# A change to a kernel

A Trainium2 kernel in raw Bass. Each change is traced through the code before it is run; then its result is given, and at the end why.

## The inputs

From the reference program:

~~~python
D_MODEL = 1024
BATCH = 1
SEQ = 256
DEPTH = 2
N_HEADS = 8
HEAD_DIM = 128
N_KV_HEADS = 2
Q_PER_KV = N_HEADS // N_KV_HEADS
ATTN_WIDTH = N_HEADS * HEAD_DIM
KV_WIDTH = N_KV_HEADS * HEAD_DIM
IDX_HEADS = 8
IDX_DIM = 64
TOPK_MAX = 256
Q_BLOCK = 128
ROPE_THETA = 500000.0
ROPE_FRACTION = 4
SSD_EXPAND = 2
SSD_INNER = SSD_EXPAND * D_MODEL
SSD_HEAD_DIM = 64
SSD_HEADS = SSD_INNER // SSD_HEAD_DIM
SSD_GROUPS = 4
SSD_HEADS_PER_GROUP = SSD_HEADS // SSD_GROUPS
SSD_STATE = 128
SSD_CONV = 4
SSD_CHUNK = 128
SSD_CONV_DIM = SSD_INNER + 2 * SSD_GROUPS * SSD_STATE
FFN_DIM = 2816
FFN_CONV = 3
NORM_EPS = 1e-6
IN_SPLITS = (ATTN_WIDTH, KV_WIDTH, KV_WIDTH, IDX_HEADS * IDX_DIM, IDX_DIM, IDX_HEADS,
             SSD_INNER, SSD_CONV_DIM, SSD_HEADS, D_MODEL, D_MODEL)
IN_COLS = (ATTN_WIDTH + 2 * KV_WIDTH + IDX_HEADS * IDX_DIM + IDX_DIM + IDX_HEADS
           + SSD_INNER + SSD_CONV_DIM + SSD_HEADS + 2 * D_MODEL)
GRID_W = 64
CTX_LEN = 256
HEAD_DIM_2 = 64
def setup_inputs(seed=0):
    out = dict(first_inputs(seed))
    for name, value in second_inputs(seed + 1).items():
        if name != "x":
            out[name + "_2"] = value
    return out
def setup_inputs(seed=0):
    import zlib
    import numpy as np
    out = dict(_drawn_inputs(seed))
    spreads = {}
    factors = {'ffn_conv_b': 2.752,
     'norm_mix_2': 2.781,
     'mla_q_norm_2': 5.552,
     'mla_kv_norm_2': 2.765,
     'gqa_q_norm_2': 8.0,
     'gqa_k_norm_2': 7.544,
     'na_rpb_2': 8.0,
     'moe_b_rg_2': 5.751,
     'moe_b_re_2': 5.723}
    for name, (base, spread) in spreads.items():
        noise = np.random.default_rng([zlib.crc32(name.encode()), seed]).standard_normal(out[name].shape)
        drawn = base * np.exp(spread * noise) if base else spread * noise
        out[name] = __import__('jax').numpy.asarray(drawn.astype(out[name].dtype))
    for name, factor in factors.items():
        out[name] = (out[name] * factor).astype(out[name].dtype)
    return out
~~~

## The kernel

This version passes the check below. Parts that the changes do not touch are left out, as marked.

~~~python
from contextlib import ExitStack
import numpy as np
import concourse.bass as bass
from concourse import mybir
F32 = mybir.dt.float32
U32 = mybir.dt.uint32
ALU = mybir.AluOpType
ACT = mybir.ActivationFunctionType
AX = mybir.AxisListType
P = 128
D = 1024
KD = D // P
SEQ = 256
TT = SEQ // P
# ... lines 15 to 17 left out
HEADS, HD, KVH = 8, 128, 2
IH, IDM = 8, 64
TOPK = min(256, SEQ // 4)
INNER, SHD, SHEADS, GROUPS, STATE = 2048, 64, 32, 4, 128
# ... lines 22 to 34 left out
HA, NOPE, ROPE, VA, QL, KVL = 8, 64, 32, 64, 384, 256
HB, KVB, HD2 = 8, 2, 64
HC = 16
NT2 = 4
GRID_W, WIN_R, WIN_C = 64, 8, 16
EXPERTS, EG, NGR, DE = 32, 8, 4, 512
CAP = 128
# ... lines 42 to 55 left out
PR = {}
# ... lines 57 to 92 left out
    rows = SEQ // GRID_W
# ... lines 94 to 101 left out
    where, cols, at = {}, [], 0
# ... lines 103 to 105 left out
        cols.append(np.ascontiguousarray(a, dtype=np.float32).reshape(P, w))
        at += w
    return np.concatenate(cols, 1), where
CONST, CONST_AT = shape_constants()
class Signal:
    def __init__(self, ctx, nc, name):
        self.sem = ctx.enter_context(nc.semaphore(name))
        self.name = name
        self.count = 0
    def mark(self, ins, by=1):
        self.count += by
        return (self, self.count)
class Buf:
    def __init__(self, t):
        self.t = t
        self.free = []
class Turn:
    def __init__(self, bufs):
        self.bufs = bufs
        self.n = 0
    def next(self):
        b = self.bufs[self.n % len(self.bufs)]
        self.n += 1
        return b
# ... lines 130 to 138 left out
def pipeline(parts, depth, aside=(), every=1):
# ... lines 140 to 152 left out
    for _ in aside:
        pass
RING = 5
class Core:
    def __init__(self, nc, ctx, A, name="", like=None, slots=None):
        self.nc, self.ctx, self.A = nc, ctx, A
# ... lines 159 to 163 left out
        self.plan, self.landings, self.taken, self.spread = [], {}, 0, []
        self.rest = []
        if like is None:
            self.waited, self.names = {}, [0]
            self.begin()
            self.slots = [ctx.enter_context(nc.sbuf_tensor(f"wslot{i}", [P, 4096], F32)) for i in range(RING)]
            self.banks = Turn([Buf(ctx.enter_context(nc.psum_tensor(f"bank{i}", [P, 512], F32))) for i in range(8)])
# ... lines 171 to 177 left out
    def sb(self, name, shape, dt=F32, ctx=None):
        self.names[0] += 1
        return (ctx or self.ctx).enter_context(self.nc.sbuf_tensor(f"{name}_{self.names[0]}", shape, dt))
    def turn(self, ctx, name, n, shape, dt=F32):
        return Turn([Buf(self.sb(f"{name}{i}", shape, dt, ctx)) for i in range(n)])
    def begin(self):
        self.stretch = self.nc.Block()
        self.block = self.stretch.__enter__()
# ... lines 186 to 193 left out
        at, shape = CONST_AT[name]
# ... lines 195 to 210 left out
        for due in self.due(eng, (sig, sig.count) if sig.count else None, *deps):
# ... lines 212 to 214 left out
        for _ in range(len(self.rest) if most is None else min(most, len(self.rest))):
# ... lines 216 to 220 left out
        marks = [(s, s.count) for s in [self.pe, self.dve, self.act, self.pool] + self.moved.bufs if s.count]
        self.settled = marks
        @self.block.tensor
        def _(e):
            for due in self.due(e, *marks):
                e.wait_ge(*due)
        @self.block.vector
        def _(e):
            for due in self.due(e, *marks):
                e.wait_ge(*due)
        @self.block.scalar
        def _(e):
            for due in self.due(e, *marks):
                e.wait_ge(*due)
        @self.block.gpsimd
        def _(e):
            for due in self.due(e, *marks):
                e.wait_ge(*due)
# ... lines 239 to 281 left out
        _, kc, n, _, _, _ = parts[0]
# ... lines 283 to 320 left out
    def tokens_out(self, tiles, xT, n_tiles, deps, use, cols=None):
        banks = [self.banks.next() for _ in range(n_tiles)]
        done = [None] * n_tiles
# ... lines 324 to 344 left out
    def features_out(self, key, xT, width, deps, use, extra=None):
        i, w, landed = self.take(key)
        kc, n = w.shape[1], w.shape[2]
        mark = None
# ... lines 349 to 364 left out
        junk, st = ctx_bufs
# ... lines 366 to 377 left out
        def _(v):
            for due in self.due(v, self.m1):
                v.wait_ge(*due)
            self.m2 = self.dve.mark(v.reciprocal(s.t[:, 2:3], s.t[:, 1:2]).then_inc(self.dve.sem, 1))
# ... lines 382 to 385 left out
        def _(v):
            for due in self.due(v, m, *deps):
                v.wait_ge(*due)
            self.m3 = self.dve.mark(v.tensor_scalar(dst, src, inv, None, ALU.mult).then_inc(self.dve.sem, 1))
        s.free = [self.m3]
# ... lines 391 to 403 left out
        b.free = [use(b.t, m)]
# ... lines 405 to 408 left out
            def _(act):
                for due in self.due(act, *deps):
                    act.wait_ge(*due)
                self.mc = self.act.mark(act.activation(dst, src, ACT.Copy).then_inc(self.act.sem, 1))
        else:
            @self.block.vector
            def _(v):
                for due in self.due(v, *deps):
                    v.wait_ge(*due)
                self.mc = self.dve.mark(v.tensor_copy(dst, src).then_inc(self.dve.sem, 1))
        return self.mc
    def rope(self, w, src, dst, cos, sin, interleaved, *deps):
        h, rot = src.shape[1], src.shape[2]
        a, b = w["ropea"].next(), w["ropeb"].next()
        at = a.t[:, 0:h * rot].rearrange("p (h r) -> p h r", h=h)
# ... lines 424 to 430 left out
        (s1, s2), (b1, b2), (n1, n2) = halves(src), halves(bt), halves(sinb)
        @self.block.vector
        def _(v):
            for due in self.due(v, *deps, *a.free, *b.free):
                v.wait_ge(*due)
            self.dve.mark(v.tensor_tensor(at, src, cosb, ALU.mult).then_inc(self.dve.sem, 1))
            self.dve.mark(v.tensor_tensor(b1, s2, n1, ALU.mult).then_inc(self.dve.sem, 1))
            for due in self.due(v, self.dve.mark(v.tensor_tensor(b2, s1, n2, ALU.mult).then_inc(self.dve.sem, 1))):
                v.wait_ge(*due)
# ... lines 440 to 451 stand in the diff
                pe.wait_ge(*due)
            self.ma = self.pe.mark(pe.matmul(b.t[:, 0:nk], q, k, start=True, stop=True).then_inc(self.pe.sem, 1))
        ready = self.ma
        b.free = None
        yield
        s, st = w["prob"].next(), w["stat"].next()
# ... lines 458 to 530 stand in the diff
        w["junk"] = K.turn(ctx, "junk", 1, [P, width])
    if rows:
        w["xn"] = K.turn(ctx, "xn", rows, [P, D])
# ... lines 534 to 536 left out
def plan_first(K, l):
    A = K.A
# ... lines 539 to 547 left out
        K.plan_tile(("ga", l, n), win, 0, KD, COL["ga"] + 512 * n, 512)
# ... lines 549 to 574 left out
def rows_to_hT(K, w, x, tiles, hT, scale_cols, shift_cols, deps):
    out = []
    for t in tiles:
        xn = w["xn"].next()
        m = K.norm_rows(w, x(t), xn.t[:, :], D, *deps, *xn.free)
        for h in range(2):
            def use(bank, mk):
                for j in range(4):
                    k = 4 * h + j
                    dst, src = hT[:, k, t * P:(t + 1) * P], bank[:, j * P:(j + 1) * P]
                    @K.block.vector
                    def _(v):
                        for due in K.due(v, mk, *deps):
                            v.wait_ge(*due)
                        if shift_cols is None:
                            K.mh = K.dve.mark(v.tensor_scalar(dst, src, scale_cols(k, t), None, ALU.mult).then_inc(K.dve.sem, 1))
# ... lines 591 to 597 left out
    return out
def first_attention(K, l, hT, hdeps, acc):
    block = K.block
# ... lines 601 to 608 stand in the diff
        vt = K.sb("vt", [P, TT, KVH * HD], ctx=ctx)
        qiT = K.sb("qiT", [P, IH // 2, SEQ], ctx=ctx)
        kiT = K.sb("kiT", [P, SEQ], ctx=ctx)
        wi = K.sb("wi", [P, TT, IH], ctx=ctx)
        score = K.sb("score", [P, TT, SEQ], ctx=ctx)
        left = K.sb("left", [P, TT, SEQ], ctx=ctx)
        top8 = K.sb("top8", [P, TT, 8], ctx=ctx)
        oT = K.sb("oT", [P, HEADS, SEQ], ctx=ctx)
        gate = K.sb("gate", [P, TT, D], ctx=ctx)
        relu = K.turn(ctx, "relu", 2, [P, SEQ])
        xT = lambda k, t: hT[:, k, t * P:(t + 1) * P]
        ready = []
        def rotated(heads, cos, sin, rot, width, put, extra=None):
            def use(t, bank, mk):
                b = tok.next()
                c = K.copy(1, b.t[:, 0:bank.shape[1]], bank, mk, *b.free)
                d3 = b.t[:, 0:heads * width].rearrange("p (h d) -> p h d", h=heads)[:, :, 0:rot]
                m = K.rope(w, d3, d3, K.c(cos)[:, t, :], K.c(sin)[:, t, :], False, mk, c)
                b.free = [put(t, b.t, m)]
# ... lines 628 to 638 stand in the diff
            return put
        def put_kv(t, rows, m):
            mv = K.copy(1, vt[:, t, :], rows[:, 256:512], m)
            def use(bank, mk):
                mm = K.copy(0, kT[:, :, t * P:(t + 1) * P], bank[:, 0:256].rearrange("p (h t) -> p h t", h=2), mk)
                ready.append(mm)
                return mm
            ready.append(mv)
            last = K.transposed([rows[:, h * P:(h + 1) * P] for h in range(2)], use, m)[0]
            put_kv.also = mv
            return last
        def use_kv(t, bank, mk):
# ... lines 651 to 654 left out
            last = put_kv(t, b.t, m)
# ... lines 656 to 658 left out
        def use_ki(t, bank, mk):
# ... lines 660 to 665 left out
            def use(bk, mk2):
                mm = K.copy(0, kiT[:, t * P:(t + 1) * P], bk[:, 0:P], mk2)
                scored.append(mm)
                return mm
            scored.append(c2)
# ... lines 671 to 678 stand in the diff
        for t in range(TT):
            for h in range(IH):
                b = K.banks.next()
                r = relu.next()
                p0 = 64 * (h % 2)
                @block.tensor
                def _(pe):
                    for due in K.due(pe, *scored, *b.free):
                        pe.wait_ge(*due)
                    K.mx = K.pe.mark(pe.matmul(b.t[:, 0:SEQ], qiT[p0:p0 + 64, h // 2, t * P:(t + 1) * P],
                                               kiT[p0:p0 + 64, :], start=True, stop=True).then_inc(K.pe.sem, 1))
                @block.scalar
                def _(act):
                    for due in K.due(act, K.mx, *r.free):
                        act.wait_ge(*due)
                    K.my = K.act.mark(act.activation(r.t[:, :], b.t[:, 0:SEQ], ACT.Relu).then_inc(K.act.sem, 1))
# ... lines 695 to 718 left out
        for r8 in range(TOPK // 8):
            for t in range(TT):
                src = score if r8 == 0 else left
                @block.vector
                def _(v):
# ... lines 724 to 727 left out
                    last[t] = K.dve.mark(v.match_replace(left[:, t, :], top8[:, t, :], src[:, t, :], TAKEN).then_inc(K.dve.sem, 1))
        for t in range(TT):
            @block.vector
            def _(v):
                for due in K.due(v, last[t]):
                    v.wait_ge(*due)
                m = K.dve.mark(v.tensor_scalar(score[:, t, :], left[:, t, :], TAKEN * 0.5, NEG, ALU.is_gt, ALU.mult).then_inc(K.dve.sem, 1))
# ... lines 735 to 751 stand in the diff
                def _(v):
                    for due in K.due(v, mk, gm[n, t]):
# ... lines 754 to 759 left out
def first_ssd(K, l, hT, hdeps, acc, cols, rows, silu_c, modrows):
    block = K.block
    with ExitStack() as ctx:
# ... lines 763 to 768 left out
        xT = lambda k, t: hT[:, k, t * P:(t + 1) * P]
# ... lines 770 to 808 left out
            def _(act):
                for due in K.due(act, K.mf, (K.dve, K.dve.count)):
                    act.wait_ge(*due)
                K.me = K.act.mark(act.activation(d(W3), d(CS), ACT.Ln).then_inc(K.act.sem, 1))
# ... lines 813 to 852 left out
            def _(v):
                for due in K.due(v, K.me):
                    v.wait_ge(*due)
                K.md = K.dve.mark(v.tensor_tensor(d(W2), d(W2), d(DTV), ALU.mult).then_inc(K.dve.sem, 1))
# ... lines 857 to 904 left out
        sets = Turn([Buf({n: K.sb(f"{n}{i}", shape, ctx=ctx) for n, shape in (
            ("xs", [P, TT, GW]), ("xdt", [P, TT, GW]), ("zs", [P, TT, GW]), ("brow", [P, STATE]), ("xdec", [P, GW]),
            ("cbT", [P, TT, P]))}) for i in range(2)])
# ... lines 908 to 943 left out
                        def _(v):
                            K.mv = K.dve.mark(v.tensor_tensor(hv(xdec[:, :]), hv(bank[:, :]), per_head(t, W2), ALU.mult).then_inc(K.dve.sem, 1))
# ... lines 946 to 955 left out
            def _(pe):
                for due in K.due(pe, K.mb, xm["dec"], *b.free):
                    pe.wait_ge(*due)
                K.mp = K.pe.mark(pe.matmul(b.t[:, :], brow[:, :], xdec[:, :], start=True, stop=True).then_inc(K.pe.sem, 1))
# ... lines 960 to 1084 left out
        pipeline([group(g) for g in range(GROUPS)], 2, beside())
# ... lines 1086 to 1100 left out
def project_residual(K, ctx, src, keys, x, use=None):
    sT = K.sb("mergedT", [P, KD, SEQ], ctx=ctx)
    ready = []
# ... lines 1104 to 1115 left out
            def _(v):
                for due in K.due(v, mk):
                    v.wait_ge(*due)
                K.mg = K.dve.mark(v.tensor_tensor(part, part, bank, ALU.add).then_inc(K.dve.sem, 1))
# ... lines 1120 to 1122 left out
    def __init__(self, K, l, ctx, silu_c, modrows):
        self.K, self.l, self.silu_c, self.modrows = K, l, silu_c, modrows
        self.acc = K.turn(ctx, "ada", 2, [P, 512])
        self.row = K.turn(ctx, "adarow", 1, [1, 512])
    def weigh(self, j):
        pending = []
        for _ in self.weighing(j, pending):
# ... lines 1130 to 1137 left out
        K = self.K
# ... lines 1139 to 1165 left out
        K = self.K
# ... lines 1167 to 1176 left out
            def _(g):
                src = K.A["b_ada_2"][self.l, 512 * j:512 * j + 512]
                K.mb = K.move(g, r.t[:, :], src.partition_broadcast(1), *r.free)
            @K.block.vector
            def _(v):
                for due in K.due(v, K.mp, K.mb):
                    v.wait_ge(*due)
                K.mv = K.dve.mark(v.tensor_tensor(r.t[:, :], b.t[0:1, :], r.t[:, :], ALU.add).then_inc(K.dve.sem, 1))
            b.free = [K.mv]
            @K.block.gpsimd
            def _(g):
                dst = self.modrows[self.l, j // 2, s:s + 1, 512 * (j % 2):512 * (j % 2) + 512]
                K.ms = K.move(g, dst, r.t[:, :], K.mv)
# ... lines 1190 to 1192 left out
    block = K.block
# ... lines 1194 to 1199 left out
        hdeps = rows_to_hT(K, w, lambda t: x[:, t, :], range(TT), hT, lambda k, t: cols("norm_ffn", k), None,
                           [(K.dve, K.dve.count)])
        done = []
# ... lines 1203 to 1207 left out
            def _(v):
                for due in K.due(v, *pd.free):
                    v.wait_ge(*due)
                K.ms = K.dve.mark(v.memset(pd.t[:, 0:FCONV - 1], 0.0).then_inc(K.dve.sem, 1))
# ... lines 1212 to 1267 left out
    A, block = K.A, K.block
    with ExitStack() as ctx:
        hT = K.sb("h1T", [P, KD, SEQ], ctx=ctx)
# ... lines 1271 to 1274 left out
        def _(g):
            K.pm = [K.move(g, colt[:, :], A["cols1"]), K.move(g, rowt[:, :], A["rows"].partition_broadcast(P))]
            K.pc = K.move(g, silu[:, :], A["cols2"][:, PD["c"]:PD["c"] + 2 * KD])
        @block.scalar
        def _(act):
            for due in K.due(act, K.pc):
                act.wait_ge(*due)
            K.ml = K.act.mark(act.activation(silu[:, :], silu[:, :], ACT.Silu).then_inc(K.act.sem, 1))
        silu_c = (silu, K.ml)
        deps = list(xdeps) + K.pm
# ... lines 1285 to 1302 left out
def plan_second(K, l):
    A = K.A
# ... lines 1305 to 1318 left out
            K.plan_tile(("na", n), A["na_w_in_2"][0], 0, KD, 512 * n, 512)
# ... lines 1320 to 1326 left out
    block = K.block
    rows = K.sb("modr", [2 * 2 * KD, P], ctx=tmp)
    shift, gain = both[:, 0], both[:, 1]
    @block.gpsimd
    def _(g):
        src = modrows[l, MSH1:MSC1 + 1].rearrange("j s (k p) -> (j s k) p", p=P)
        K.pm = K.move(g, rows[:, :], src, *K.settled)
# ... lines 1334 to 1350 left out
def add_gated(K, ctx, x_of, keys, xT, tiles, rows, deps):
    tmp = K.turn(ctx, "gated", 2, [P, 512])
    for n, key in enumerate(keys):
        def use(i, bank, mk):
# ... lines 1355 to 1358 left out
            def _(v):
                for due in K.due(v, mk, *tm.free, *deps):
                    v.wait_ge(*due)
                m = K.dve.mark(v.tensor_tensor(tm.t[:, :], bank, rows(t)[:, 512 * n:512 * n + 512], ALU.mult).then_inc(K.dve.sem, 1))
# ... lines 1363 to 1365 left out
            tm.free = [K.mg]
            return K.mg
        K.tokens_out([key], lambda k, i: xT(k, tiles[i]), len(tiles), deps, use)
# ... lines 1369 to 1385 stand in the diff
            def use(t, bank, mk):
                b = tok.next()
                c = K.copy(1, b.t[:, 0:bank.shape[1]], bank, mk, *b.free)
# ... lines 1389 to 1399 left out
                def put(bk, mk2):
# ... lines 1401 to 1408 left out
                    return K.mv
                b.free = [K.transposed([b.t[:, j * P:(j + 1) * P] for j in range(width // P)], put, m)[0], *extra]
                return c
# ... lines 1412 to 1423 stand in the diff
                b = tok.next()
                m = c = K.copy(1, b.t[:, :], bank, mk, *b.free)
# ... lines 1426 to 1432 stand in the diff
            def use_kv(t, bank, mk):
                b = tok.next()
                rows = b.t[:, :].rearrange("p (h d) -> p h d", h=4)
                src = bank.rearrange("p (h d) -> p h d", h=4)
                c = K.copy(1, rows[:, :, 0:NOPE], src[:, :, 0:NOPE], mk, *b.free)
# ... lines 1438 to 1464 stand in the diff
        kk = K.turn(ctx, "kk", 2, [P, 2, 2, HD2])
        qT = K.sb("qbT", [P, HB // 2, NT2 * P], ctx=ctx)
        kT = K.sb("kbT", [P, KVB, NT2 * P], ctx=ctx)
        vb = K.sb("vb", [P, NT2, KVB, HD2], ctx=ctx)
        xT = lambda k, t: hT[:, k, t * P:(t + 1) * P]
        ready = []
        state = {"free": []}
        def head_norm(rows, heads, norm, t, *deps):
# ... lines 1473 to 1475 left out
            def _(v):
                for due in K.due(v, *deps, *state["free"]):
                    v.wait_ge(*due)
                m = K.dve.mark(v.tensor_tensor(s3, rows, rows, ALU.mult).then_inc(K.dve.sem, 1))
# ... lines 1480 to 1483 left out
            def _(act):
                for due in K.due(act, K.mv):
                    act.wait_ge(*due)
                K.ml = K.act.mark(act.activation(sm[:, 8:8 + heads], sm[:, 0:heads], ACT.Sqrt, bias=K.eps[:, 0:1],
                                                 scale=1.0 / HD2).then_inc(K.act.sem, 1))
            @block.vector
            def _(v):
                for due in K.due(v, K.ml):
                    v.wait_ge(*due)
                m = K.dve.mark(v.reciprocal(sm[:, 0:heads], sm[:, 8:8 + heads]).then_inc(K.dve.sem, 1))
# ... lines 1494 to 1499 left out
                K.mv = K.dve.mark(v.tensor_tensor(
                    rows, rows, rowt[:, PR[norm]:PR[norm] + HD2].unsqueeze(1).broadcast_to([P, heads, HD2]), ALU.mult).then_inc(K.dve.sem, 1))
# ... lines 1502 to 1505 left out
            return m
        def use_q(t, bank, mk):
            b = tok.next()
# ... lines 1509 to 1517 stand in the diff
        def use_kv(t, bank, mk):
            b, kd = tok.next(), kk.next()
            c = K.copy(1, b.t[:, 0:256], bank, mk, *b.free)
# ... lines 1521 to 1525 left out
            def put(bk, mk2):
                mm = K.copy(0, kT[:, :, t * P:(t + 1) * P], bk[:, 0:256].rearrange("p (h t) -> p h t", h=2), mk2)
                ready.append(mm)
                return mm
            ready.append(mv)
            b.free = [m2, mv]
# ... lines 1532 to 1547 stand in the diff
    rows_n = SEQ // GRID_W
    span_c = 2 * WIN_C - 1
    K.windows = K.nc.dram_tensor("bias_windows", [GRID_W, HC, SPAN_R, GRID_W], F32).ap()
    @K.block.gpsimd
    def _(g):
        K.spread = []
# ... lines 1554 to 1556 left out
            K.spread.append(K.move(g, K.windows[c], src))
def neighbourhood_attention(K, hT, hdeps, oT):
    block = K.block
# ... lines 1560 to 1629 stand in the diff
    xg = K.turn(ctx, "xg", 3, [CAP, D])
    xgT = K.turn(ctx, "xgT", 2, [P, KD, CAP])
    gs = K.turn(ctx, "gs", 2, [P, DE // P, CAP])
# ... lines 1633 to 1645 left out
    def widen(b):
        x, mk = got[b]
        xt = xgT.next()
        per = 512 // CAP
        ready = []
# ... lines 1651 to 1665 left out
        x.free = [K.mp]
# ... lines 1667 to 1681 left out
        xt.free = [K.mp]
# ... lines 1683 to 1687 left out
        def _(act):
            for due in K.due(act, mg, *g_.free):
                act.wait_ge(*due)
            K.ml = K.act.mark(act.activation(flat(g_), bg.t[:, 0:n], ACT.Silu).then_inc(K.act.sem, 1))
        bg.free = [K.ml]
        @block.vector
        def _(v):
            for due in K.due(v, K.ml, mu, *a_.free):
                v.wait_ge(*due)
            K.mv = K.dve.mark(v.tensor_tensor(flat(a_), flat(g_), bu.t[:, 0:n], ALU.mult).then_inc(K.dve.sem, 1))
        bu.free = g_.free = [K.mv]
# ... lines 1699 to 1703 left out
        ms = []
# ... lines 1705 to 1718 left out
        a_.free = [K.mp]
        @block.gpsimd
        def _(g):
            y.free = [K.move(g, y_dram[b * CAP:(b + 1) * CAP, :], y.t[:, :], *ms)]
# ... lines 1723 to 1736 left out
        X = K.apart(ctx, f"further{l}", 3)
# ... lines 1738 to 1747 left out
        for bank in K.banks.bufs:
            bank.free = []
def moe(K, l, streams, hT, modrows, rowt, dram):
    block, A = K.block, K.A
# ... lines 1752 to 1827 left out
                def _(g):
                    hstored.append(K.move(g, h_dram[t * P:(t + 1) * P, :], xn.t[:, :], m))
# ... lines 1830 to 2027 left out
            def _(g):
                K.mt = K.move(g, tokidx[:, :], ids_dram.rearrange("(p n) a -> p (n a)", n=nb), *scattered)
# ... lines 2030 to 2040 left out
            def _(g):
                for _, s in streams:
                    gm.append(broadcast_row(g, gate[:, s, :], MG2, s, *K.settled))
# ... lines 2044 to 2073 left out
        row = K.sb("row", [P, D], ctx=ctx)
        @K.block.gpsimd
        def _(g):
            K.ms = K.move(g, row[:, :], row_src.partition_broadcast(P), *K.settled)
# ... lines 2078 to 2082 left out
            def _(v):
                for due in K.due(v, m, rm):
                    v.wait_ge(*due)
                K.mv = K.dve.mark(v.tensor_tensor(dst[:, t, :], xn.t[:, :], row[:, :], ALU.mult).then_inc(K.dve.sem, 1))
            xn.free = [K.mv]
        K.settle()
def second_block(K, x, modrows, out):
    A, block, nc = K.A, K.block, K.nc
    with ExitStack() as ctx:
        hT = K.sb("hT", [P, KD, NT2 * P], ctx=ctx)
# ... lines 2093 to 2096 left out
        def _(g):
            K.pm = [K.move(g, colt[:, :], A["cols2"]), K.move(g, rowt[:, :], A["rows"].partition_broadcast(P)),
                    K.move(g, xc[:, :, :], A["ctx_2"].rearrange("(t p) d -> p t d", p=P))]
# ... lines 2100 to 2106 left out
        for l in range(2):
# ... lines 2108 to 2137 left out
            dram = (nc.dram_tensor(f"slot_tokens{l}", [nb * CAP, 1], U32).ap(),
                    nc.dram_tensor(f"h_rows{l}", [blocks_of(l)[0] * P, D], F32).ap(),
# ... lines 2140 to 2143 left out
        def _(g):
            for due in K.due(g, K.move(g, out.rearrange("(t p) d -> p t d", p=P), x[:, :, :], *K.settled)):
                g.wait_ge(*due)
# ... lines 2147 to 2158 left out
    rows = [f(i[n]).reshape(-1) for n in ("ssd_dt_bias", "ssd_a_log", "ssd_d", "gqa_q_norm_2", "gqa_k_norm_2")]
# ... lines 2160 to 2174 left out
        K = Core(nc, ctx, A)
# ... lines 2176 to 2183 left out
        def _(g):
            K.pm = [K.move(g, K.const[:, :], A["constants"]),
                    K.move(g, x[:, :, :], A["x"].rearrange("(t p) d -> p t d", p=P))]
        @K.block.vector
        def _(v):
            K.pm.append(K.dve.mark(v.memset(K.eps[:, :], EPS).then_inc(K.dve.sem, 1)))
# ... lines 2190 to 2212 left out
~~~

## The check

Each version is built for the chip and then run in the instruction-level simulator with its race detector on. The run must end, and the outputs must be finite and agree with the reference within bounds. A version can fail by a data race, a semaphore race, a deadlock, NaN or inf, wrong values, a read of memory that it has not written, or a refusal by the build. The simulator fills memory that was never written with NaN and refuses most reads of bytes that still belong to an earlier tile.

## Change 1, to the kernel above

~~~diff
--- before.py
+++ after.py
@@ -440,12 +440,10 @@
             self.mr = self.dve.mark(v.tensor_tensor(dst, at, bt, ALU.add).then_inc(self.dve.sem, 1))
         a.free = b.free = [self.mr]
         return self.mr
-    def attend(self, w, q, k, values, nk, scale, bias, out, deps):
-        self_ = self
+    def attend(self, w, q, k, values, nk, bias, first, put, deps):
         b = self.banks.next()
         kt = nk // P
         dv = values[0].shape[1]
-        po = out.start_partition if not callable(out.start_partition) else out.start_partition()
         @self.block.tensor
         def _(pe):
             for due in self.due(pe, *deps, *b.free):
@@ -458,73 +456,91 @@
         st.free, stfree = [], st.free
         @self.block.vector
         def _(v):
-            for due in self.due(v, ready, *stfree, *s.free, *deps):
+            for due in self.due(v, ready, *stfree, *deps):
                 v.wait_ge(*due)
             if bias is not None:
-                m = self.dve.mark(v.scalar_tensor_tensor(out=s.t[:, 0:nk], in0=b.t[:, 0:nk], scalar=scale,
-                                                         in1=bias, op0=ALU.mult, op1=ALU.add).then_inc(self.dve.sem, 1))
-                b.free = [m]
-                for due in self.due(v, m):
-                    v.wait_ge(*due)
-                self.ma = self.dve.mark(v.tensor_reduce(st.t[:, 0:1], s.t[:, 0:nk], AX.X, ALU.max, negate=True).then_inc(self.dve.sem, 1))
-            else:
-                self.ma = self.dve.mark(v.tensor_reduce(st.t[:, 0:1], b.t[:, 0:nk], AX.X, ALU.max, negate=True).then_inc(self.dve.sem, 1))
-                if scale != 1.0:
-                    for due in self.due(v, self.ma):
-                        v.wait_ge(*due)
-                    self.ma = self.dve.mark(v.tensor_scalar(st.t[:, 0:1], st.t[:, 0:1], scale, None, ALU.mult).then_inc(self.dve.sem, 1))
+                for due in self.due(v, self.dve.mark(v.tensor_tensor(b.t[:, first:nk], b.t[:, first:nk], bias, ALU.add)
+                                                     .then_inc(self.dve.sem, 1))):
+                    v.wait_ge(*due)
+            self.ma = self.dve.mark(v.tensor_reduce(st.t[:, 0:1], b.t[:, 0:nk], AX.X, ALU.max, negate=True)
+                                    .then_inc(self.dve.sem, 1))
         top = self.ma
         @self.block.scalar
         def _(act):
             for due in self.due(act, top, *s.free):
                 act.wait_ge(*due)
-            src = s.t[:, 0:nk] if bias is not None else b.t[:, 0:nk]
-            self.ma = self.act.mark(act.activation(s.t[:, 0:nk], src, ACT.Exp, bias=st.t[:, 0:1],
-                                                   scale=1.0 if bias is not None else scale,
+            self.ma = self.act.mark(act.activation(s.t[:, 0:nk], b.t[:, 0:nk], ACT.Exp, bias=st.t[:, 0:1],
                                                    accum_out=st.t[:, 1:2]).then_inc(self.act.sem, 1))
-        if bias is None:
-            b.free = [self.ma]
+        b.free = [self.ma]
         exps = self.ma
         yield
-        @self.block.vector
-        def _(v):
-            for due in self.due(v, exps):
-                v.wait_ge(*due)
-            for due in self.due(v, self.dve.mark(v.reciprocal(st.t[:, 2:3], st.t[:, 1:2]).then_inc(self.dve.sem, 1))):
-                v.wait_ge(*due)
-            self.ma = self.dve.mark(v.tensor_scalar(s.t[:, 0:nk], s.t[:, 0:nk], st.t[:, 2:3], None, ALU.mult).then_inc(self.dve.sem, 1))
-        st.free = [self.ma]
+        yield
         b2 = self.banks.next()
-        probs = self.ma
         @self.block.tensor
         def _(pe):
-            for due in self.due(pe, probs, *b2.free):
+            for due in self.due(pe, exps, *b2.free):
                 pe.wait_ge(*due)
             for i in range(kt):
                 ins = pe.transpose(b2.t[:, i * P:(i + 1) * P], s.t[:, i * P:(i + 1) * P], self.ident)
             self.ma = self.pe.mark(ins.then_inc(self.pe.sem, 1))
         turned = s.free = [self.ma]
         b2.free = None
+        pt = w["probT"].next()
+        w["turns"] += 1
+        m = self.copy(w["turns"] % 2 if w["share"] == 2 else 1, pt.t[:, 0:nk], b2.t[:, 0:nk], *turned, *pt.free)
+        b2.free = [m]
+        @self.block.vector
+        def _(v):
+            for due in self.due(v, exps):
+                v.wait_ge(*due)
+            self.ma = self.dve.mark(v.reciprocal(st.t[:, 2:3], st.t[:, 1:2]).then_inc(self.dve.sem, 1))
+        inverse = self.ma
         yield
-        pt = w["probT"].next()
-        m = self.copy(1, pt.t[:, 0:nk], b2.t[:, 0:nk], *turned, *pt.free)
-        b2.free = [m]
+        yield
         b3 = self.banks.next()
         @self.block.tensor
         def _(pe):
             for due in self.due(pe, m, *b3.free):
                 pe.wait_ge(*due)
             for i in range(kt):
-                ins = pe.matmul(b3.t[po:po + dv, 0:P], values[i], pt.t[:, i * P:(i + 1) * P],
-                                start=(i == 0), stop=(i == kt - 1))
+                ins = pe.matmul(b3.t[:, 0:dv], pt.t[:, i * P:(i + 1) * P], values[i], start=(i == 0), stop=(i == kt - 1))
             self.ma = self.pe.mark(ins.then_inc(self.pe.sem, 1))
         pt.free = [self.ma]
         summed = self.ma
-        b3.free = None
+        row, dst = put.rows()
+        @self.block.vector
+        def _(v):
+            for due in self.due(v, summed, inverse, *row.free):
+                v.wait_ge(*due)
+            self.ma = self.dve.mark(v.tensor_scalar(dst, b3.t[:, 0:dv], st.t[:, 2:3], None, ALU.mult)
+                                    .then_inc(self.dve.sem, 1))
+        scaled = self.ma
+        st.free = b3.free = [scaled]
         yield
-        m = self.copy(0, out, b3.t[po:po + dv, 0:P], summed)
-        b3.free = [m]
-        w["done"].append(m)
+        put.finished(scaled)
+class HeadRows:
+    def __init__(self, K, bufs, oT, first, t, per, width, done):
+        self.K, self.bufs, self.oT, self.first, self.t = K, bufs, oT, first, t
+        self.per, self.width, self.done = per, width, done
+        self.taken, self.marks, self.sets = 0, [], []
+    def rows(self):
+        if self.taken % self.per == 0:
+            self.sets.append(self.bufs.next())
+        at = self.width * (self.taken % self.per)
+        self.taken += 1
+        return self.sets[-1], self.sets[-1].t[:, at:at + self.width]
+    def finished(self, mark):
+        K = self.K
+        self.marks.append(mark)
+        if len(self.marks) % self.per:
+            return
+        row, n, t = self.sets.pop(0), self.per * self.width // P, self.t
+        at = self.first + (len(self.marks) // self.per - 1) * n
+        def use(bank, mk):
+            return K.copy(0, self.oT[:, at:at + n, t * P:(t + 1) * P], bank[:, 0:n * P].rearrange("p (h t) -> p h t", h=n), mk)
+        turned, copied = K.transposed([row.t[:, j * P:(j + 1) * P] for j in range(n)], use, *self.marks)
+        row.free = [turned]
+        self.done.append(copied)
 def work_buffers(K, ctx, width=D, rows=2):
     w = {"stat": K.turn(ctx, "stat", 12, [P, 4])}
     if width:
@@ -601,8 +617,10 @@
     with ExitStack() as ctx:
         w = work_buffers(K, ctx, 0, 0)
         w["ropea"], w["ropeb"] = (K.turn(ctx, n, 2, [P, 256]) for n in ("ropea", "ropeb"))
-        w["prob"] = K.turn(ctx, "prob", 6, [P, SEQ])
-        w["probT"] = K.turn(ctx, "probT", 5, [P, SEQ])
+        w["prob"] = K.turn(ctx, "prob", 5, [P, SEQ])
+        w["probT"] = K.turn(ctx, "probT", 4, [P, SEQ])
+        w["turns"], w["share"] = 0, 2
+        orow = K.turn(ctx, "orow", 2, [P, 4 * HD])
         tok = K.turn(ctx, "tok", 4, [P, 512])
         qT = K.sb("qT", [P, HEADS, SEQ], ctx=ctx)
         kT = K.sb("kT", [P, KVH, SEQ], ctx=ctx)
@@ -628,11 +646,17 @@
                 return c
             return use
         scored = []
-        def put_heads(dst, first, ready=ready):
+        def put_heads(dst, first, ready=ready, scale=1.0):
             def put(t, rows, m):
                 def use(bank, mk):
-                    mm = K.copy(0, dst[:, first:first + 4, t * P:(t + 1) * P],
-                                bank[:, 0:512].rearrange("p (h t) -> p h t", h=4), mk)
+                    @block.vector
+                    def _(v):
+                        for due in K.due(v, mk):
+                            v.wait_ge(*due)
+                        K.mc = K.dve.mark(v.tensor_scalar(dst[:, first:first + 4, t * P:(t + 1) * P],
+                                                          bank[:, 0:512].rearrange("p (h t) -> p h t", h=4), scale, None,
+                                                          ALU.mult).then_inc(K.dve.sem, 1))
+                    mm = K.mc
                     ready.append(mm)
                     return mm
                 return K.transposed([rows[:, h * P:(h + 1) * P] for h in range(4)], use, m)[0]
@@ -671,8 +695,7 @@
             b.free = [K.transposed([b.t[:, 0:128]], use, m2)[0]]
             return c2
         K.tokens_later(("kiwi", l), xT, TT, hdeps, use_ki)
-        qs = rotated(4, "cosa", "sina", HD // 4, HD, put_heads(qT, 0)), rotated(4, "cosa", "sina", HD // 4, HD,
-                                                                               put_heads(qT, 4))
+        qs = [rotated(4, "cosa", "sina", HD // 4, HD, put_heads(qT, 4 * n, ready, HD ** -0.5)) for n in range(2)]
         K.tokens_later(("q", l, 0), xT, TT, hdeps, qs[0])
         K.flush()
         last = [None, None]
@@ -735,17 +758,17 @@
                 for due in K.due(v, m):
                     v.wait_ge(*due)
                 last[t] = K.dve.mark(v.tensor_tensor(score[:, t, :], score[:, t, :], K.c("causal")[:, t, :], ALU.add).then_inc(K.dve.sem, 1))
-        w["done"] = []
+        attended = []
         jobs = []
-        for h in range(HEADS):
-            g = h // (HEADS // KVH)
-            for t in range(TT):
-                nk = (t + 1) * P
+        for t in range(TT):
+            nk = (t + 1) * P
+            rows = HeadRows(K, orow, oT, 0, t, 4, HD, attended)
+            for h in range(HEADS):
+                g = h // (HEADS // KVH)
                 jobs.append(K.attend(w, qT[:, h, t * P:(t + 1) * P], kT[:, g, 0:nk],
-                                     [vt[:, i, g * HD:(g + 1) * HD] for i in range(t + 1)], nk, HD ** -0.5,
-                                     score[:, t, 0:nk], oT[:, h, t * P:(t + 1) * P], [last[t], *ready]))
-        pipeline(jobs, 6, K.tokens_steps(("ga", l, 1), xT, TT, hdeps, use_gate(1)), 3)
-        attended = list(w["done"])
+                                     [vt[:, i, g * HD:(g + 1) * HD] for i in range(t + 1)], nk,
+                                     score[:, t, 0:nk], 0, rows, [last[t], *ready]))
+        pipeline(jobs, 7, K.tokens_steps(("ga", l, 1), xT, TT, hdeps, use_gate(1)), 3)
         for n in range(2):
             def use(t, bank, mk):
                 @block.vector
@@ -1369,17 +1392,17 @@
 def latent_attention(K, ctx0, hT, hdeps, oT, cols):
     block = K.block
     with ExitStack() as ctx:
-        w = work_buffers(K, ctx, 384, 0)
-        w["ropea"], w["ropeb"] = (K.turn(ctx, n, 1, [P, 128]) for n in ("ropea", "ropeb"))
-        w["prob"] = K.turn(ctx, "prob", 3, [P, 512])
-        w["probT"] = K.turn(ctx, "probT", 2, [P, 512])
-        tok = K.turn(ctx, "tok", 3, [P, 384])
-        cqT = K.sb("cqT", [P, QL // P, NT2 * P], ctx=ctx)
-        ckvT = K.sb("ckvT", [P, KVL // P, NT2 * P], ctx=ctx)
-        kr = K.sb("kr", [P, NT2, ROPE], ctx=ctx)
+        w = work_buffers(K, ctx, 0, 0)
         qT = K.sb("qaT", [NOPE + ROPE, HA, NT2 * P], ctx=ctx)
         kT = K.sb("kaT", [NOPE + ROPE, HA, NT2 * P], ctx=ctx)
         va = K.sb("va", [P, NT2, HA, VA], ctx=ctx)
+        early = ExitStack()
+        w["junk"] = K.turn(early, "junk", 1, [P, 384])
+        w["ropea"], w["ropeb"] = (K.turn(early, n, 1, [P, 128]) for n in ("ropea", "ropeb"))
+        tok = K.turn(early, "tok", 4, [P, 384])
+        cqT = K.sb("cqT", [P, QL // P, NT2 * P], ctx=early)
+        ckvT = K.sb("ckvT", [P, KVL // P, NT2 * P], ctx=early)
+        kr = K.sb("kr", [P, NT2, ROPE], ctx=early)
         xT = lambda k, t: hT[:, k, t * P:(t + 1) * P]
         ready, low = [], []
         def use_low(width, norm, dst):
@@ -1412,12 +1435,17 @@
             return use
         K.tokens_out([("cq",)], xT, NT2, hdeps, use_low(QL, "q_norm", cqT))
         K.tokens_out([("ckv",)], xT, NT2, hdeps, use_low(KVL, "kv_norm", ckvT))
-        def put_heads(dst, n, t, rows, *ms):
+        def put_heads(dst, n, t, rows, scale, *ms):
             def put(bank, mk):
-                mm = K.copy(1, dst[:, 4 * n:4 * n + 4, t * P:(t + 1) * P],
-                            bank[0:96, :].rearrange("p (h t) -> p h t", h=4), mk)
-                ready.append(mm)
-                return mm
+                @block.scalar
+                def _(act):
+                    for due in K.due(act, mk):
+                        act.wait_ge(*due)
+                    K.mc = K.act.mark(act.activation(dst[:, 4 * n:4 * n + 4, t * P:(t + 1) * P],
+                                                     bank[0:96, :].rearrange("p (h t) -> p h t", h=4), ACT.Copy, scale=scale)
+                                      .then_inc(K.act.sem, 1))
+                ready.append(K.mc)
+                return K.mc
             return K.transposed([rows[:, 96 * h:96 * h + 96] for h in range(4)], put, *ms)[0]
         for n in range(2):
             def use_q(t, bank, mk):
@@ -1426,7 +1454,7 @@
                 if t >= 2:
                     part = b.t[:, :].rearrange("p (h d) -> p h d", h=4)[:, :, NOPE:96]
                     m = K.rope(w, part, part, K.c("cos2a")[:, t - 2, :], K.c("sin2a")[:, t - 2, :], True, c)
-                b.free = [put_heads(qT, n, t, b.t, m)]
+                b.free = [put_heads(qT, n, t, b.t, (NOPE + ROPE) ** -0.5, m)]
                 return c
             K.tokens_out([("qup", n)], lambda k, t: cqT[:, k, t * P:(t + 1) * P], NT2, low, use_q)
         for n in range(2):
@@ -1438,27 +1466,35 @@
                 mv = K.copy(1, va[:, t, 4 * n:4 * n + 4, :], src[:, :, NOPE:P], mk)
                 m = K.copy(0, rows[:, :, NOPE:96], kr[:, t:t + 1, :].broadcast_to([P, 4, ROPE]), *low, *b.free)
                 ready.append(mv)
-                b.free = [put_heads(kT, n, t, b.t, m, c)]
+                b.free = [put_heads(kT, n, t, b.t, 1.0, m, c)]
                 return mv
             K.tokens_out([("kvup", n)], lambda k, t: ckvT[:, k, t * P:(t + 1) * P], NT2, low, use_kv)
-        w["done"] = []
+        early.close()
+        w["prob"] = K.turn(ctx, "prob", 4, [P, 512])
+        w["probT"] = K.turn(ctx, "probT", 3, [P, 512])
+        w["turns"], w["share"] = 0, 2
+        orow = K.turn(ctx, "orow", 2, [P, 4 * VA])
+        for b in w["prob"].bufs + w["probT"].bufs + orow.bufs:
+            b.free = [(K.pe, K.pe.count), (K.act, K.act.count), (K.dve, K.dve.count)]
+        done = []
         jobs = []
-        for h in range(HA):
-            for t in range(NT2):
-                nk = 256 if t < 2 else 512
-                p0 = 64 * (h % 2)
+        for t in range(NT2):
+            nk = 256 if t < 2 else 512
+            rows = HeadRows(K, orow, oT, 0, t, 4, VA, done)
+            for h in range(HA):
                 jobs.append(K.attend(w, qT[:, h, t * P:(t + 1) * P], kT[:, h, 0:nk],
-                                     [va[:, i, h, :] for i in range(nk // P)], nk, (NOPE + ROPE) ** -0.5, None,
-                                     oT[p0:p0 + 64, h // 2, t * P:(t + 1) * P], ready))
-        pipeline(jobs, 3)
+                                     [va[:, i, h, :] for i in range(nk // P)], nk, None, 0, rows, ready))
+        pipeline(jobs, 7)
         K.settle()
 def grouped_attention(K, hT, hdeps, oT, rowt):
     block = K.block
     with ExitStack() as ctx:
         w = work_buffers(K, ctx, 0, 0)
         w["ropea"], w["ropeb"] = (K.turn(ctx, n, 1, [P, 512]) for n in ("ropea", "ropeb"))
-        w["prob"] = K.turn(ctx, "prob", 3, [P, 512])
-        w["probT"] = K.turn(ctx, "probT", 2, [P, 512])
+        w["prob"] = K.turn(ctx, "prob", 4, [P, 512])
+        w["probT"] = K.turn(ctx, "probT", 3, [P, 512])
+        w["turns"], w["share"] = 0, 2
+        orow = K.turn(ctx, "orow", 2, [P, 4 * HD2])
         sq = K.sb("sq", [P, 512], ctx=ctx)
         sm = K.sb("sm", [P, 16], ctx=ctx)
         tok = K.turn(ctx, "tok", 3, [P, 512])
@@ -1509,9 +1545,14 @@
             c = K.copy(1, b.t[:, :], bank, mk, *b.free)
             m = head_norm(b.t[:, :].rearrange("p (h d) -> p h d", h=HB), HB, "gq_norm", t, c)
             def put(bk, mk2):
-                mm = K.copy(0, qT[:, :, t * P:(t + 1) * P], bk[:, :].rearrange("p (h t) -> p h t", h=4), mk2)
-                ready.append(mm)
-                return mm
+                @block.vector
+                def _(v):
+                    for due in K.due(v, mk2):
+                        v.wait_ge(*due)
+                    K.mc = K.dve.mark(v.tensor_scalar(qT[:, :, t * P:(t + 1) * P], bk[:, :].rearrange("p (h t) -> p h t", h=4),
+                                                      HD2 ** -0.5, None, ALU.mult).then_inc(K.dve.sem, 1))
+                ready.append(K.mc)
+                return K.mc
             b.free = [K.transposed([b.t[:, j * P:(j + 1) * P] for j in range(4)], put, m)[0]]
             return c
         K.tokens_out([("gq",)], xT, NT2, hdeps, use_q)
@@ -1532,16 +1573,16 @@
             kd.free = [K.transposed([kd.t[:, g, :, :].rearrange("p a d -> p (a d)") for g in range(2)], put, m2)[0]]
             return c
         K.tokens_out([("gkv",)], xT, NT2, hdeps, use_kv)
-        w["done"] = []
+        done = []
         jobs = []
-        for h in range(HB):
-            for t in range(NT2):
-                nk = 256 if t < 2 else 512
+        for t in range(NT2):
+            nk = 256 if t < 2 else 512
+            rows = HeadRows(K, orow, oT, 4, t, 4, HD2, done)
+            for h in range(HB):
                 p0, g = 64 * (h % 2), h // (HB // KVB)
                 jobs.append(K.attend(w, qT[p0:p0 + 64, h // 2, t * P:(t + 1) * P], kT[p0:p0 + 64, g, 0:nk],
-                                     [vb[:, i, g, :] for i in range(nk // P)], nk, HD2 ** -0.5, None,
-                                     oT[p0:p0 + 64, 4 + h // 2, t * P:(t + 1) * P], ready))
-        pipeline(jobs, 3)
+                                     [vb[:, i, g, :] for i in range(nk // P)], nk, None, 0, rows, ready))
+        pipeline(jobs, 7)
         K.settle()
 SPAN_R = 2 * (SEQ // GRID_W) - 1
 def spread_bias(K):
@@ -1560,70 +1601,87 @@
     rows_n = SEQ // GRID_W
     with ExitStack() as ctx:
         w = work_buffers(K, ctx, 0, 0)
-        w["prob"] = K.turn(ctx, "prob", 3, [P, 512])
-        w["probT"] = K.turn(ctx, "probT", 2, [P, 512])
-        tok = K.turn(ctx, "tok", 3, [P, 512])
-        bias = K.turn(ctx, "bias", 3, [P, TT, 512])
+        bias = K.turn(ctx, "bias", 2, [P, 4, TT, SEQ])
         qT = K.sb("qnT", [P, HC // 2, SEQ], ctx=ctx)
         kT = K.sb("knT", [P, HC // 2, NT2 * P], ctx=ctx)
         vn = K.sb("vn", [P, NT2, HC * HD2], ctx=ctx)
-        ready = []
-        for b in bias.bufs:
+        early = ExitStack()
+        tok = K.turn(early, "tok", 4, [P, 512])
+        ready, fetched = [], {}
+        def fetch(n):
+            b, marks = bias.next(), []
+            @block.gpsimd
+            def _(g):
+                for r in range(rows_n):
+                    q0 = GRID_W * (r % 2)
+                    for i in range(4):
+                        marks.append(K.move(g, b.t[q0:q0 + GRID_W, i, r // 2, :].rearrange("p (a b) -> p a b", a=rows_n),
+                                            K.windows[:, 4 * n + i, rows_n - 1 - r:2 * rows_n - 1 - r, :],
+                                            *b.free, *K.settled, *K.spread))
+            fetched[n] = b, marks
+        def add_window(n):
+            b, marks = fetched[n]
             @block.vector
             def _(v):
-                b.free = [K.dve.mark(v.memset(b.t[:, :, 0:SEQ], 0.0).then_inc(K.dve.sem, 1))]
-        def turned(dst, n):
+                for due in K.due(v, *marks):
+                    v.wait_ge(*due)
+                for i in range(4):
+                    K.mv = K.dve.mark(v.tensor_tensor(b.t[:, i, :, :], b.t[:, i, :, :], K.c("window"), ALU.add)
+                                      .then_inc(K.dve.sem, 1))
+            fetched[n] = b, [K.mv]
+        fetch(0)
+        fetch(1)
+        def turned(dst, n, scale):
             def use(i, bank, mk):
                 b = tok.next()
                 c = K.copy(1, b.t[:, :], bank, mk, *b.free)
                 def put(bk, mk2):
-                    mm = K.copy(0, dst[:, 4 * n:4 * n + 4, i * P:(i + 1) * P],
-                                bk[:, :].rearrange("p (h t) -> p h t", h=4), mk2)
-                    ready.append(mm)
-                    return mm
+                    @block.vector
+                    def _(v):
+                        for due in K.due(v, mk2):
+                            v.wait_ge(*due)
+                        K.mc = K.dve.mark(v.tensor_scalar(dst[:, 4 * n:4 * n + 4, i * P:(i + 1) * P],
+                                                          bk[:, :].rearrange("p (h t) -> p h t", h=4), scale, None,
+                                                          ALU.mult).then_inc(K.dve.sem, 1))
+                    ready.append(K.mc)
+                    return K.mc
                 b.free = [K.transposed([b.t[:, j * P:(j + 1) * P] for j in range(4)], put, c)[0]]
                 return c
             return use
         for n in range(2):
-            K.tokens_out([("na", n)], lambda k, t: hT[:, k, (t + 2) * P:(t + 3) * P], TT, hdeps, turned(qT, n))
+            K.tokens_out([("na", n)], lambda k, t: hT[:, k, (t + 2) * P:(t + 3) * P], TT, hdeps, turned(qT, n, HD2 ** -0.5))
         for n in range(2):
-            K.tokens_out([("na", 2 + n)], lambda k, t: hT[:, k, t * P:(t + 1) * P], NT2, hdeps, turned(kT, n))
+            add_window(n)
+            K.tokens_out([("na", 2 + n)], lambda k, t: hT[:, k, t * P:(t + 1) * P], NT2, hdeps, turned(kT, n, 1.0))
         for n in range(2):
             def use_v(t, bank, mk):
                 m = K.copy(1, vn[:, t, 512 * n:512 * n + 512], bank, mk)
                 ready.append(m)
                 return m
             K.tokens_out([("na", 4 + n)], lambda k, t: hT[:, k, t * P:(t + 1) * P], NT2, hdeps, use_v)
-        w["done"] = []
-        def head(h):
-            b = bias.next()
-            marks = []
-            @block.gpsimd
-            def _(g):
-                for r in range(rows_n):
-                    src = K.windows[:, h, rows_n - 1 - r:2 * rows_n - 1 - r, :]
-                    q0 = GRID_W * (r % 2)
-                    dst = b.t[q0:q0 + GRID_W, r // 2, SEQ:2 * SEQ].rearrange("p (a b) -> p a b", a=rows_n)
-                    marks.append(K.move(g, dst, src, *b.free, *K.spread))
-            @block.vector
-            def _(v):
-                for due in K.due(v, *marks):
-                    v.wait_ge(*due)
-                K.mv = K.dve.mark(v.tensor_tensor(b.t[:, :, SEQ:2 * SEQ], b.t[:, :, SEQ:2 * SEQ], K.c("window"), ALU.add).then_inc(K.dve.sem, 1))
-            m = K.mv
+        early.close()
+        w["prob"] = K.turn(ctx, "prob", 4, [P, 512])
+        w["probT"] = K.turn(ctx, "probT", 3, [P, 512])
+        w["turns"], w["share"] = 1, 1
+        orow = [K.turn(ctx, f"orow{t}_", 2, [P, 4 * HD2]) for t in range(TT)]
+        for b in w["prob"].bufs + w["probT"].bufs + orow[0].bufs + orow[1].bufs:
+            b.free = [(K.pe, K.pe.count), (K.act, K.act.count), (K.dve, K.dve.count)]
+        done = []
+        rows = [HeadRows(K, orow[t], oT, 0, t, 4, HD2, done) for t in range(TT)]
+        def head(h, t):
+            n, i = h // 4, h % 4
+            if t == 0 and i == 0 and n >= 2:
+                add_window(n)
+            b, added = fetched[n]
             p0 = 64 * (h % 2)
-            jobs = [K.attend(w, qT[p0:p0 + 64, h // 2, t * P:(t + 1) * P], kT[p0:p0 + 64, h // 2, :],
-                             [vn[:, i, h * HD2:(h + 1) * HD2] for i in range(NT2)], 512, HD2 ** -0.5, b.t[:, t, :],
-                             oT[p0:p0 + 64, h // 2, t * P:(t + 1) * P], [*ready, m]) for t in range(TT)]
-            while jobs:
-                for j in list(jobs):
-                    try:
-                        next(j)
-                    except StopIteration:
-                        jobs.remove(j)
-                yield
-            b.free = [(K.dve, K.dve.count)]
-        pipeline([head(h) for h in range(HC)], 2)
+            yield from K.attend(w, qT[p0:p0 + 64, h // 2, t * P:(t + 1) * P], kT[p0:p0 + 64, h // 2, :],
+                                [vn[:, k, h * HD2:(h + 1) * HD2] for k in range(NT2)], 512, b.t[:, i, t, :], SEQ,
+                                rows[t], [*ready, *added])
+            if t == TT - 1 and i == 3:
+                b.free = [(K.dve, K.dve.count)]
+                if n + 2 < HC // 4:
+                    fetch(n + 2)
+        pipeline([head(h, t) for n in range(HC // 4) for t in range(TT) for h in range(4 * n, 4 * n + 4)], 7)
         K.settle()
 def run_experts(K, ctx, l, blocks, tokidx, routed, h_dram, y_dram):
     block = K.block
~~~

### Trace

1. The hunks in order.
- `attend`: new signature; bias added in place in the score bank; `Exp` reads PSUM; normalisation moved after the value product; an output row in SBUF; more yields.
- `HeadRows`: collects four heads, transposes them, copies them to `oT`.
- `first_attention`: prob 6 to 5, probT 5 to 4, `orow` x2, queries scaled on VectorE, depth 7.
- `latent_attention`: `early` stack closed before prob 4, probT 3 and orow 2; query scale in an `ACT.Copy`.
- `grouped_attention`: the same job form, with scaling on VectorE.
- `neighbourhood_attention`: bias buffers `[P, 4, TT, SEQ]` x2, `fetch`/`add_window`, early tok, two orow turns.

2. Stages of a job: 0 scores; 1 bias, max, exp; 2 empty; 3 transpose, copy, reciprocal; 4 empty; 5 value product and scaling; 6 `put.finished`. The body of `pipeline` is left out; its name, and a depth equal to the seven stages, fit one new job per round. The counts below use that.

3. Is the bias add legal and ordered? `tensor_tensor(b.t[:, first:nk], b.t[:, first:nk], bias, ALU.add)` has one PSUM input and one SBUF input and writes fp32, which the Trainium skill's PSUM page allows. It waits for `ready` (matmul) and `deps`. The reduce waits for the add's own mark, `Exp` waits for `top`, and the next user of the bank waits for the exp. Shapes: first attention 0:128 or 0:256; neighbourhood 256:512 against `b.t[:, i, t, :]` of 256. These agree.

4. VectorE lost `*s.free`. Does it still write `s`? No. Only `Exp` writes it, and that waits `*s.free`. `s` is taken at stage 1 and its free mark recorded at stage 3. Job 0 takes slot 0 in round 1, jobs 1 and 2 take slots 1 and 2 in rounds 2 and 3, and job 0 records in round 3. With 4 buffers job 4 reuses slot 0 in round 5. The mark is in place.

5. probT is taken at stage 3 and recorded at stage 5. Of three buffers, job 0 takes slot 0 in round 3 and records in round 5; job 3 takes slot 0 in round 6. This clears by one round. The `turns` alternation changes only the engine; `copy` waits `*turned, *pt.free` on either, and its mark `m` gates both the product and `b2.free`.

6. `st`: 12 buffers, taken at stage 1, recorded at stage 5, so five or so are live. The reciprocal waits `exps`. The scaling waits `summed` and `inverse`. By the VectorE page a semaphore makes such a same-engine read after write safe, and `inverse` supplies it.

7. Banks: can `*b.free` meet None? Only `b` holds None across a yield, for one round. A round takes one score bank, one b2, one b3, sometimes one transpose bank, and side work of perhaps two: under eight takes between setting and clearing. `tokens_steps` is left out, but its call is unchanged, and `attend` still takes three banks a round. b2 and b3 are now freed inside one stage.

8. Value product: `pt` block i is keys by queries, `values[i]` keys by dv, so the output is queries by dv, in fp32 at one bank. Unnormalised probabilities times values, then times 1/sum per query row, equals the old result. `values` readiness is waited for by TensorE at stage 0.

9. `HeadRows`: width 128 gives n = 4; after 4 marks at = 0, after 8 at = 4. Width 64 gives n = 2, at = 0, 2 (first + 4 in grouped), and up to 6 in neighbourhood. Column 64*(h%2) of block h//2 becomes the partition, matching the old `p0` placement. In the round of job 3's stage 6, job 4 calls `rows()`; `sets.pop(0)` still takes the older set in either order. Slot 0 returns at job 8, round 13, while `row.free` was set in round 9. Neighbourhood gives each t its own turn, so interleaving of t does not mix sets. `K.transposed` is given all marks. Its pair return is in left-out lines; earlier uses index `[0]`.

10. Scaling: `put_heads(qT, 4 * n, ready, HD ** -0.5)` fits `(dst, first, ready, scale)`; indexer callers keep 1.0. In latent both calls pass the scale in position. ScalarE computes func(scale*in), so Copy with a scale multiplies, as the Trainium skill's ScalarE page gives. Keys get 1.0, so the scale is applied once everywhere.

11. Memory reuse after `early.close()`: who last touched tok, cqT, ckvT, kr, junk and the rope buffers? TensorE, ScalarE and VectorE only. Every new prob, probT and orow buffer starts with the current counts of these three, and its first writer waits for them: `Exp` for s, `copy` for pt, the scaling for row. `w["junk"]` is set by hand before `norm_rows`, since width 0 omits it. No DMA writes the early buffers.

12. Bias prefetch: `fetch(0)` and `fetch(1)` issue 16 DMAs each, waiting `K.settled` and `K.spread`. Do they share semaphores unsafely? Line 211 waits `(sig, sig.count)` before each reuse. Destination `b.t[q0:q0+64, i, r // 2, :]` viewed [64, 4, 64] matches the source; r = 0..3 fills both halves and both tiles, so the dropped memset is not missed. `add_window` waits all 16 marks, and its last mark covers the four adds on one queue.

13. Order of refetch: jobs run n, t, h. Set 0 is jobs 0..7; job 7 ends in round 13, all bias reads were emitted by then, and `b.free` takes the VectorE count before `fetch(2)`. Set 2's `add_window` is at job 16, round 16, so `fetched[2]` exists. Set 3: fetched in round 21, used at job 24. No KeyError and no overwrite of a buffer in use.

14. Space: neighbourhood's changed buffers go from 12+6+4+6 = 28 KiB to 16+8+6+4 = 34 KiB at the peak. Latent shrinks by closing `early`; first attention grows by 2 KiB. The whole total cannot be formed from the printed lines, so this stays a small risk.

15. Deadlock: each added wait names a mark already emitted, so in-order queues cannot form a cycle.

16. Forecast: nothing followed reaches a fault. The riskiest new access is the reuse of the early bytes by prob, probT and orow; the line `b.free = [(K.pe, K.pe.count), (K.act, K.act.count), (K.dve, K.dve.count)]` closes it. What remains is the hidden pipeline body and the space total. A pass is expected.

Verdict before the run: it passes the check (chance of passing: 84 in 100).

### Result

The version passed the check. It also gave the right result on a Trainium2 chip.

## Why change 1 passed

A near version failed with a data race:

~~~text
RaceCondition: Single-core race (core 0)
READ(orow0_49) without proper synchronization with prior op WRITE(orow0_49) which is DVE instruction #146, but this READ is only synchronized with DVE instructions through #145.
Prior Instruction I-1140 : DVE TensorScalarPtr wait:S[tensor_done]>=58 out=[dt.float32@orow0_49_set+256:[[512, 128], [1, 128]]] in=[dt.float32@bank1_set:[[512, 128], [1, 128]], dt.float32@stat2_26_set+2:[[4, 128], [1, 1]]] op0=AluOpType.mult reverse0=False op1=AluOpType.bypass reverse1=False apply_transpose=False is_tensor_scalar_addr=False is_scalar_tensor_tensor=False is_tensor_tensor_scan=False negate_second_output=False  update:S[vector_done]++1
[cut]
~~~

From that version to this one:

~~~diff
--- before.py
+++ after.py
@@ -515,7 +515,8 @@
             self.ma = self.dve.mark(v.tensor_scalar(dst, b3.t[:, 0:dv], st.t[:, 2:3], None, ALU.mult)
                                     .then_inc(self.dve.sem, 1))
-        st.free = b3.free = [self.ma]
+        scaled = self.ma
+        st.free = b3.free = [scaled]
         yield
-        put.finished(self.ma)
+        put.finished(scaled)
 class HeadRows:
     def __init__(self, K, bufs, oT, first, t, per, width, done):
~~~

The easiest place to break is the mark that crosses the last yield of `attend`. `self.ma` is one attribute of `Core`, shared by all jobs, and other jobs rewrite it at several stages. This version stores it first, `scaled = self.ma`, then yields, then calls `put.finished(scaled)`. `HeadRows.finished` passes `*self.marks` to `K.transposed`: four such marks for the first row, and the earlier ones as well for later rows, since the list is never cleared. The transposes therefore wait for all four scalings of the row.

The near version called `put.finished(self.ma)` after the yield, so it recorded whatever mark another job had left there. The message shows the effect. The prior write to `orow0_49` is the VectorE multiply by `stat2_26`, updating `vector_done`. It starts at offset 256, the third head's 128 columns, and is DVE instruction #146. The read was synchronized only through #145. The message does not name the reader; it is likely a TensorE transpose in `finished`. The last writer of `self.ma` is in left-out scheduling, but the two versions differ in this capture alone.

The deciding rule comes from code and message: a mark that a job uses after a yield must be copied before it out of an attribute that other jobs rewrite, here into a local variable. The other marks that cross a yield are held so: `ready`, `exps`, `m`, `inverse`. The chip run of this version was right; the near version on a chip was not run.

The trace in hindsight. The forecast was right, but the decisive line went unexamined. Step 9 recounted slots and said "`K.transposed` is given all marks", without asking whether each mark belonged to its own job after the yield; `scaled` is never mentioned. Step 16 named the reuse of the early bytes as riskiest instead. Steps 2 and 7 rested on the left-out `pipeline` and `tokens_steps` bodies, step 9 on the left-out `transposed`. The build and run settle the space doubt of step 14, which leaves out that grouped attention grows by 2 + 2 + 2 = 6 KiB.

To carry over. When a change makes a generator job hand a mark to code after a yield, check that the mark was copied from the shared attribute into a local before the yield, and that the consumer waits on that copy.
